# A change to a kernel

A Trainium2 kernel in Tile. Each change is traced through the code before it is run; then its result is given, and at the end why.

## The inputs

From the reference program:

~~~python
D_MODEL = 1024
BATCH = 1
SEQ = 512
DEPTH = 2
N_MIXERS = 4
EXPAND = 2
D_INNER = EXPAND * D_MODEL
EPS = 1e-6
SSD_HEAD_DIM = 64
SSD_HEADS = D_INNER // SSD_HEAD_DIM
SSD_GROUPS = 8
SSD_HPG = SSD_HEADS // SSD_GROUPS
SSD_STATE = 128
SSD_CONV = 5
SSD_CHUNK = 128
SSD_CONV_DIM = D_INNER + 2 * SSD_GROUPS * SSD_STATE
SSD_PROJ = D_INNER + SSD_CONV_DIM + 2 * SSD_HEADS
GLA_HEADS = 4
GLA_DK = D_MODEL // 2 // GLA_HEADS
GLA_DV = D_INNER // GLA_HEADS
GLA_RANK = 16
GLA_NORMALIZER = 16.0
GLA_CHUNK = 64
GLA_QK = GLA_HEADS * GLA_DK
GLA_PROJ = 2 * GLA_QK + 2 * D_INNER + 2 * GLA_RANK
HY_ORDER = 2
HY_SHORT = 3
HY_EMB = 33
HY_BANDS = (HY_EMB - 1) // 2
HY_FFN = 64
HY_INNER = 2
HY_FAST_PCT = 0.3
HY_SLOW_PCT = 1.5
HY_TARGET = 1e-2
HY_PROJ = (HY_ORDER + 2) * D_INNER
HY_FILT = 2 * HY_ORDER * D_INNER
ML_HEADS = 4
ML_DH = D_INNER // ML_HEADS
ML_DK = ML_DH // 2
ML_CONV = 5
ML_CHUNK = 64
ML_PROJ = 3 * D_INNER + 4 * ML_HEADS
DEPTH_2 = 1
CONV_CH = D_MODEL // 2
def setup_inputs(seed=0):
    out = dict(first_inputs(seed))
    for name, value in second_inputs(seed + 1).items():
        if name != "x":
            out[name + "_2"] = value
    return out
def setup_inputs(seed=0):
    import zlib
    import numpy as np
    out = dict(_drawn_inputs(seed))
    spreads = {}
    factors = {'ssd_d': 5.594,
     'ssd_gnorm': 3.005,
     'gla_norm': 3.199,
     'gla_b_gate': 8.0,
     'gla_onorm': 6.421,
     'norm_mix_g_2': 6.617,
     'conv_b_2': 4.364,
     'conv_ln_g_2': 7.59,
     'conv_ln_b_2': 8.0,
     'q_norm_g_2': 8.0,
     'kv_norm_g_2': 8.0,
     'norm_xattn_g_2': 8.0,
     'norm_mem_g_2': 8.0,
     'norm_mlp_g_2': 10.12,
     'final_norm_g_2': 7.969}
    for name, (base, spread) in spreads.items():
        noise = np.random.default_rng([zlib.crc32(name.encode()), seed]).standard_normal(out[name].shape)
        drawn = base * np.exp(spread * noise) if base else spread * noise
        out[name] = jnp.asarray(drawn.astype(out[name].dtype))
    for name, factor in factors.items():
        out[name] = (out[name] * factor).astype(out[name].dtype)
    return out
~~~

## The kernel

This version passes the check below. Parts that the changes do not touch are left out, as marked.

~~~python
import math
import numpy as np
from contextlib import ExitStack, contextmanager
import concourse.bass as bass
import concourse.tile as tile
from concourse import mybir
from concourse.masks import make_identity
from concourse._compat import with_exitstack
F32 = mybir.dt.float32
F32R = mybir.dt.float32r
I32 = mybir.dt.int32
U32 = mybir.dt.uint32
AF = mybir.ActivationFunctionType
ALU = mybir.AluOpType
PSUM = bass.MemoryType.PSUM
DRAM = bass.MemoryType.DRAM
P = 128
S = 512
NT = 4
D = 1024
KD = 8
EPS = 1e-6
BIG = 1.0e30
EARLY = 60
WSP = 4
PMM = 3
class Cols:
    def __init__(self, kb, items):
        self.kb = kb
        self.at = {}
        rows = 0
        for name, ap, n in items:
            self.at[name] = rows
            rows += n
        nt = (rows + P - 1) // P
        self.cols = kb.const.tile([P, nt * P], F32, name="cols")
        self.todo = [[] for _ in range(nt)]
        for name, ap, n in items:
            r = self.at[name]
            d = 0
            while d < n:
                t, o = divmod(r + d, P)
                m = min(n - d, P - o)
                self.todo[t].append((o, m, ap[d : d + m]))
                d += m
    def load(self, tiles=None):
        nc, kb = self.kb.nc, self.kb
        for t, parts in enumerate(self.todo):
            if tiles is not None and t not in tiles:
                continue
            raw = kb.act.tile([P, P], F32, tag="colraw", name="colraw", bufs=2)
            used = max(o + m for o, m, _ in parts)
            for o, m, ap in parts:
                nc.scalar.dma_start(raw[o : o + m], ap)
            ps = kb.psc.tile([P, P], F32, tag="sc", name="colps")
            nc.tensor.transpose(ps[:, :used], raw[:used], kb.ident[:used, :used])
            nc.scalar.copy(self.cols[:, t * P : t * P + used], ps[:, :used])
    def __call__(self, name, i=0):
        c = self.at[name] + i
        return self.cols[:, c : c + 1]
class KB:
    def __init__(self, ctx, tc, I, out):
        self.tc, self.nc, self.I, self.out = tc, tc.nc, I, out
        nc = self.nc
        pool = lambda name, bufs, **k: ctx.enter_context(tc.tile_pool(name=name, bufs=bufs, **k))
        self.const = pool("const", 1)
        self.wraw = pool("wraw", 2)
        self.wsp = pool("wsp", WSP)
        self.act = pool("act", 1)
        self.pmm = pool("pmm", PMM, space=PSUM)
        self.psc = pool("psc", 8 - PMM, space=PSUM)
        self.dram = pool("dram", 1, space=DRAM)
        self.ident = self.const.tile([P, P], F32, name="ident")
        make_identity(nc, self.ident)
        self.ones = self.const.tile([P, P], F32, name="ones")
        nc.gpsimd.memset(self.ones, 1.0)
        self.mhalf = self.const.tile([P, 8], F32, name="mhalf")
        nc.gpsimd.memset(self.mhalf, -0.5)
        self.hT = self.const.tile([P, KD, S], F32, name="hT")
        self.uh = self.const.tile([P, KD, S], F32R, name="uh")
        self.ul = self.const.tile([P, KD, S], F32R, name="ul")
    def chunk_mask(self, pool):
        nc = self.nc
        m = pool.tile([P, S], F32, name="chmask")
        nc.gpsimd.memset(m, 1.0)
        nc.gpsimd.memset(m.rearrange("p (c l) -> p c l", l=P)[:, :, 0:1], 0.0)
        return m
    def early(self):
        return self.tc.high_priority(offset=EARLY)
    @contextmanager
    def later(self, n):
        self.tc.cur_priority += n
        yield
        self.tc.cur_priority -= n
    def load_w(self, src, k):
        raw = self.wraw.tile([P, 2048], F32, tag="w", name="wraw")
        n = src.shape[1]
        v = raw[:, : k * n].rearrange("p (k n) -> p k n", n=n)
        with self.early():
            self.nc.sync.dma_start(v, src.rearrange("(k p) n -> p k n", p=P))
        return v
    def split(self, v):
        nc = self.nc
        k, n = v.shape[1], v.shape[2]
        hi = self.wsp.tile([P, 1024], F32R, tag="wh", name="whi")[:, : k * n].rearrange("p (k n) -> p k n", n=n)
        lo = self.wsp.tile([P, 1024], F32R, tag="wl", name="wlo")[:, : k * n].rearrange("p (k n) -> p k n", n=n)
        with self.early():
            nc.scalar.copy(hi, v)
            nc.vector.tensor_tensor(out=lo, in0=v, in1=hi.bitcast(F32), op=ALU.subtract)
        return hi, lo
    def mm3(self, out, ah, al, bh, bl, start, stop):
        nc = self.nc
        nc.tensor.matmul(out, lhsT=ah, rhs=bh, start=start, stop=False)
        nc.tensor.matmul(out, lhsT=ah, rhs=bl, start=False, stop=False)
        nc.tensor.matmul(out, lhsT=al, rhs=bh, start=False, stop=stop)
    def chan(self, W, c0, m, emit, xh=None, xl=None, k=KD):
        xh = self.uh if xh is None else xh
        xl = self.ul if xl is None else xl
        n = xh.shape[2]
        per = 2048 // (k * P)
        for i0 in range(0, m, per):
            g = min(per, m - i0)
            raw = self.load_w(W[:, c0 + i0 * P : c0 + (i0 + g) * P], k)
            step = max(1, 1024 // (k * P))
            for j0 in range(0, g, step):
                gg = min(step, g - j0)
                hi, lo = self.split(raw[:, :, j0 * P : (j0 + gg) * P])
                for j in range(gg):
                    ps = self.pmm.tile([P, S], F32, tag="mm", name="mmps")
                    for kk in range(k):
                        self.mm3(ps[:, :n], hi[:, kk, j * P : (j + 1) * P], lo[:, kk, j * P : (j + 1) * P],
                                 xh[:, kk, :], xl[:, kk, :], kk == 0, kk == k - 1)
                    emit(i0 + j0 + j, ps[:, :n])
    def tok(self, W, c0, emit, xh=None, xl=None, k=KD, width=256):
        xh = self.uh if xh is None else xh
        xl = self.ul if xl is None else xl
        nt = xh.shape[2] // P
        raw = self.load_w(W[:, c0 : c0 + width], k)
        q = max(1, 1024 // width)
        parts = []
        for k0 in range(0, k, q):
            parts.append(self.split(raw[:, k0 : min(k, k0 + q), :]))
        for t in range(nt):
            ps = self.pmm.tile([P, S], F32, tag="mm", name="mmps")
            for kk in range(k):
                hi, lo = parts[kk // q]
                self.mm3(ps[:, :width], xh[:, kk, t * P : (t + 1) * P], xl[:, kk, t * P : (t + 1) * P],
                         hi[:, kk % q, :], lo[:, kk % q, :], kk == 0, kk == k - 1)
            emit(t, ps[:, :width])
    def hilo(self, hi, lo, src, scale):
        nc = self.nc
        nc.scalar.activation(hi, src, AF.Copy, scale=scale) if not isinstance(scale, float) or scale != 1.0 else nc.scalar.copy(hi, src)
        if isinstance(scale, float) and scale == 1.0:
            nc.vector.tensor_tensor(out=lo, in0=src, in1=hi.bitcast(F32), op=ALU.subtract)
        else:
            nc.vector.scalar_tensor_tensor(out=lo, in0=src, scalar=scale, in1=hi.bitcast(F32),
                                           op0=ALU.mult, op1=ALU.subtract)
    def sums(self, acc):
        nc = self.nc
        n = acc.shape[1] // P
        ps = self.psc.tile([P, NT, 2], F32, tag="sc", name="stps")
        for j in range(n):
            nc.tensor.matmul(ps[:, j, 0:1], lhsT=acc[:, j * P : (j + 1) * P], rhs=self.ones[:, 0:1], start=True, stop=True)
        return ps[:, :n, 0]
    def power(self, dst, src):
        self.nc.gpsimd.tensor_tensor(out=dst, in0=src, in1=self.mhalf[:, : src.shape[1]], op=ALU.pow)
    def rstd_from_sums(self, acc, width, name):
        nc = self.nc
        sm = self.sums(acc)
        n = sm.shape[1]
        ms = self.act.tile([P, n], F32, tag="ms", name="ms", bufs=2)
        nc.vector.tensor_scalar(out=ms, in0=sm, scalar1=1.0 / width, scalar2=EPS, op0=ALU.mult, op1=ALU.add)
        rs = self.const.tile([P, n], F32, name=name)
        self.power(rs, ms)
        return rs
    def row_bcast(self, rs, dst):
        nc = self.nc
        n = rs.shape[1]
        ps = self.psc.tile([P, S], F32, tag="sc", name="rbps")
        for j in range(n):
            nc.tensor.matmul(ps[:, j * P : (j + 1) * P], lhsT=rs[:, j : j + 1].to_broadcast([P, P]), rhs=self.ident,
                             start=True, stop=True)
        nc.scalar.copy(dst, ps[:, : n * P])
    def squares(self, src, acc, first, scale=1.0):
        nc = self.nc
        if first:
            nc.scalar.activation(acc, src, AF.Square, scale=scale)
        else:
            sq = self.act.tile([P, S], F32, tag="sq", name="sq")
            nc.scalar.activation(sq, src, AF.Square, scale=scale)
            nc.vector.tensor_tensor(out=acc, in0=acc, in1=sq, op=ALU.add)
    def norm(self, gname, name):
        acc = self.act.tile([P, S], F32, tag="nacc", name="nacc", bufs=2)
        for k in range(KD):
            self.squares(self.hT[:, k, :], acc, k == 0)
            self.hilo(self.uh[:, k, :], self.ul[:, k, :], self.hT[:, k, :], self.cols(gname, k))
        rs = self.rstd_from_sums(acc, D, name)
        R = self.const.tile([P, S], F32, tag="R", name="R")
        self.row_bcast(rs, R)
        rh = self.const.tile([P, NT], F32, name=name + "h")
        self.nc.vector.tensor_scalar(out=rh, in0=rs, scalar1=0.5, scalar2=None, op0=ALU.mult)
        return rs, rh, R
    def load_x(self, x, gname):
        nc = self.nc
        xr = x.rearrange("(t p) d -> t p d", p=P)
        st = self.const.tile([P, 3, NT], F32, name="xstat")
        xt, xs = [], []
        for t in range(NT):
            a = self.wsp.tile([P, D], F32, tag="wh", name="xt")
            nc.sync.dma_start(a, xr[t])
            xt.append(a)
        for t in range(NT):
            b = self.wsp.tile([P, D], F32, tag="wl", name="xs")
            nc.scalar.activation(b, xt[t], AF.Square, accum_out=st[:, 0, t : t + 1])
            nc.vector.tensor_scalar(out=st[:, 1, t : t + 1], in0=st[:, 0, t : t + 1], scalar1=1.0 / D, scalar2=EPS,
                                    op0=ALU.mult, op1=ALU.add)
            nc.gpsimd.tensor_tensor(out=st[:, 2, t : t + 1], in0=st[:, 1, t : t + 1], in1=self.mhalf[:, 0:1], op=ALU.pow)
            nc.vector.tensor_scalar(out=b, in0=xt[t], scalar1=st[:, 2, t : t + 1], scalar2=None, op0=ALU.mult)
            xs.append(b)
        for k in range(KD):
            ps = self.psc.tile([P, S], F32, tag="sc", name="xps")
            for t in range(NT):
                nc.tensor.transpose(ps[:, t * P : (t + 1) * P], xs[t][:, k * P : (k + 1) * P], self.ident)
            self.hilo(self.uh[:, k, :], self.ul[:, k, :], ps, self.cols(gname, k))
        for k in range(KD):
            ps = self.psc.tile([P, S], F32, tag="sc", name="xps")
            for t in range(NT):
                nc.tensor.transpose(ps[:, t * P : (t + 1) * P], xt[t][:, k * P : (k + 1) * P], self.ident)
            nc.scalar.copy(self.hT[:, k, :], ps)
    def out_proj(self, W, r0, parts):
        nc = self.nc
        ks = [(h, l, i) for h, l in parts for i in range(h.shape[1])]
        k = len(ks)
        per = 2048 // (k * P)
        for i0 in range(0, KD, per):
            raw = self.load_w(W[r0 : r0 + k * P, i0 * P : (i0 + per) * P], k)
            step = 1024 // (k * P)
            for j0 in range(0, per, step):
                hi, lo = self.split(raw[:, :, j0 * P : (j0 + step) * P])
                for j in range(step):
                    m = i0 + j0 + j
                    ps = self.pmm.tile([P, S], F32, tag="mm", name="ops")
                    for kk, (yh, yl, i) in enumerate(ks):
                        self.mm3(ps, hi[:, kk, j * P : (j + 1) * P], lo[:, kk, j * P : (j + 1) * P],
                                 yh[:, i, :], yl[:, i, :], kk == 0, kk == k - 1)
                    nc.vector.tensor_tensor(out=self.hT[:, m, :], in0=ps, in1=self.hT[:, m, :], op=ALU.add)
class SSD:
    G = 8
    def __init__(self, kb):
        self.kb = kb
        self.nc = kb.nc
        I = kb.I
        self.W = I["ssd_w_in"][0]
        self.Wo = I["ssd_w_out"][0]
    def prepare(self, ctx):
        kb, nc = self.kb, self.nc
        pool = lambda name, bufs, **k: ctx.enter_context(kb.tc.tile_pool(name=name, bufs=bufs, **k))
        self.p1 = pool("ssd1", 1)
        self.p2 = pool("ssd2", 2)
        c = self.p1
        self.chmask = kb.chunk_mask(c)
        n = 160 + 32
        self.cw = c.tile([P, n], F32, name="cw")
        a = kb.cols.at["ssd_conv_w"]
        nc.vector.tensor_scalar(out=self.cw, in0=kb.cols.cols[:, a : a + n], scalar1=0.5, scalar2=None, op0=ALU.mult)
    def steps(self):
        kb, nc, I = self.kb, self.nc, self.kb.I
        c = self.p1
        hb = c.tile([64, 2], F32, name="hb")
        nc.scalar.dma_start(hb[:, 0:1], I["ssd_dt_bias"][0].rearrange("d h -> (d h)").unsqueeze(1))
        nc.scalar.dma_start(hb[:, 1:2], I["ssd_a_log"][0].rearrange("d h -> (d h)").unsqueeze(1))
        self.dbc = c.tile([P, 32], F32, name="dbc")
        nc.scalar.dma_start(self.dbc, I["ssd_d"][0].partition_broadcast(P))
        raw = kb.wraw.tile([P, KD, 64], F32, tag="w", name="dtraw")
        nc.sync.dma_start(raw, self.W[:, 6144:6208].rearrange("(k p) n -> p k n", p=P))
        hi, lo = kb.split(raw)
        ps = kb.pmm.tile([64, S], F32, tag="mm", name="dtps")
        for k in range(KD):
            kb.mm3(ps, hi[:, k, :], lo[:, k, :], kb.uh[:, k, :], kb.ul[:, k, :], k == 0, k == KD - 1)
        tg = dict(xd="sa", cum="cbs")
        t = lambda nm: c.tile([64, S], F32, tag=tg.get(nm, "e0"), name=nm, bufs=1 if nm in tg else 5)
        xd, ta, tb, dt, la, cum = t("xd"), t("ta"), t("tb"), t("dt"), t("la"), t("cum")
        nc.scalar.copy(xd, ps)
        nc.scalar.activation(ta, xd, AF.Abs, bias=hb[:, 0:1])
        nc.scalar.activation(ta, ta, AF.Exp, scale=-1.0)
        nc.vector.tensor_scalar(out=dt, in0=xd, scalar1=hb[:, 0:1], scalar2=0.0, op0=ALU.add, op1=ALU.max)
        nc.vector.tensor_scalar(out=tb, in0=ta, scalar1=2.0, scalar2=None, op0=ALU.add)
        nc.vector.reciprocal(tb, tb)
        nc.vector.tensor_tensor(out=ta, in0=ta, in1=tb, op=ALU.mult)
        nc.vector.tensor_tensor(out=tb, in0=ta, in1=ta, op=ALU.mult)
        pl = la
        nc.vector.tensor_scalar(out=pl, in0=tb, scalar1=1.0 / 15, scalar2=None, op0=ALU.mult)
        for k in range(6, 0, -1):
            nc.vector.scalar_tensor_tensor(out=pl, in0=pl, scalar=1.0 / (2 * k + 1), in1=tb, op0=ALU.add, op1=ALU.mult)
        nc.vector.scalar_tensor_tensor(out=pl, in0=pl, scalar=1.0, in1=ta, op0=ALU.add, op1=ALU.mult)
        nc.vector.scalar_tensor_tensor(out=dt, in0=pl, scalar=2.0, in1=dt, op0=ALU.mult, op1=ALU.add)
        ea = c.tile([64, 1], F32, name="ea")
        nc.scalar.activation(ea, hb[:, 1:2], AF.Exp)
        nc.vector.tensor_scalar(out=la, in0=dt, scalar1=ea, scalar2=-1.0, op0=ALU.mult, op1=ALU.mult)
        nc.vector.tensor_tensor_scan(out=cum, data0=self.chmask[:64], data1=la, initial=0.0, op0=ALU.mult, op1=ALU.add)
        tot = c.tile([64, NT], F32, name="tot")
        nc.vector.tensor_copy(tot, cum.rearrange("p (c l) -> p c l", l=P)[:, :, P - 1])
        totb = tot.unsqueeze(2).to_broadcast([64, NT, P])
        v3 = lambda a: a.rearrange("p (c l) -> p c l", l=P)
        nc.vector.tensor_tensor(out=cum[32:64], in0=la[32:64], in1=cum[32:64], op=ALU.subtract)
        nc.vector.tensor_tensor(out=v3(cum)[32:64], in0=v3(cum)[32:64], in1=totb[32:64], op=ALU.add)
        self.cumd = kb.dram.tile([64, S], F32, name="cumd")
        nc.sync.dma_start(self.cumd, cum)
        wt = xd
        nc.vector.tensor_tensor(out=v3(wt), in0=totb, in1=v3(cum), op=ALU.subtract)
        nc.scalar.activation(wt, wt, AF.Exp)
        nc.vector.tensor_tensor(out=wt, in0=wt, in1=dt, op=ALU.mult)
        nc.scalar.activation(ta, cum, AF.Exp)
        et = c.tile([64, NT], F32, name="et")
        nc.scalar.activation(et, tot, AF.Exp)
        nc.vector.tensor_scalar(out=tb, in0=dt, scalar1=1.0e-19, scalar2=None, op0=ALU.max)
        nc.scalar.activation(tb, tb, AF.Ln)
        nc.vector.tensor_tensor(out=tb, in0=tb, in1=cum, op=ALU.subtract)
        outs = []
        for nm, src in (("nlb", tb), ("ec", ta), ("wt", wt)):
            ps = kb.psc.tile([P, NT, 64], F32, tag="sc", name="dtt")
            for j in range(NT):
                nc.tensor.transpose(ps[:, j, :], src[:, j * P : (j + 1) * P], kb.ident[:64, :64])
            o = c.tile([P, NT, 64], F32, name=nm)
            nc.vector.tensor_copy(o, ps)
            outs.append(o)
        self.nlb, self.ec, self.wt = outs
        dg = c.tile([64, NT, 64], F32, name="dg")
        nc.vector.tensor_tensor(out=dg, in0=et.unsqueeze(2).to_broadcast([64, NT, 64]),
                                in1=kb.ident[:64, :64].unsqueeze(1).to_broadcast([64, NT, 64]), op=ALU.mult)
        ps = kb.psc.tile([P, NT, 64], F32, tag="sc", name="etps")
        nc.tensor.matmul(ps, lhsT=kb.ones[:64], rhs=dg, start=True, stop=True)
        self.et = c.tile([P, NT, 64], F32, name="etb")
        nc.vector.tensor_copy(self.et, ps)
    def conv(self, ct, ps, acc):
        kb, nc = self.kb, self.nc
        w = lambda j: self.cw[:, j * 32 + ct : j * 32 + ct + 1]
        xp = self.p2.tile([P, S + 4], F32, tag="xp", name="xp")
        nc.gpsimd.memset(xp[:, 0:2], 0.0)
        nc.gpsimd.memset(xp[:, S + 2 :], 0.0)
        nc.scalar.copy(xp[:, 2 : S + 2], ps)
        nc.scalar.activation(acc, xp[:, 2 : S + 2], AF.Identity, scale=w(2), bias=self.cw[:, 160 + ct : 161 + ct])
        for j in (0, 1, 3, 4):
            nc.vector.scalar_tensor_tensor(out=acc, in0=xp[:, j : j + S], scalar=w(j), in1=acc, op0=ALU.mult, op1=ALU.add)
        th = xp[:, 2 : S + 2]
        nc.scalar.activation(th, acc, AF.Tanh)
        nc.vector.scalar_tensor_tensor(out=acc, in0=th, scalar=1.0, in1=acc, op0=ALU.add, op1=ALU.mult)
    def project_xbc(self, g):
        kb, nc = self.kb, self.nc
        outs = {}
        def xbc(key, ct):
            def f(i, ps):
                o = self.p2.tile([P, S], F32, tag=f"xc{key}{i}", name=f"xc{key}", bufs=1 if key == "x" else 2)
                self.conv(ct + i, ps, o)
                outs[key, i] = o
            return f
        kb.chan(self.W, 2048 + 2048 + 128 * g, 1, xbc("B", 16 + g))
        kb.chan(self.W, 2048 + 3072 + 128 * g, 1, xbc("C", 24 + g))
        kb.chan(self.W, 2048 + 256 * g, 2, xbc("x", 2 * g))
        return dict(g=g, B=outs["B", 0], C=outs["C", 0], x=[outs["x", 0], outs["x", 1]])
    def transposes(self, st):
        kb, nc = self.kb, self.nc
        xt = st["xt"] = self.p2.tile([P, NT, 256], F32, tag="xtok", name="xtok")
        bt = st["bt"] = self.p2.tile([P, NT, P], F32, tag="btok", name="btok", bufs=1)
        for src, dst in ((st["B"], bt), (st["x"][0], xt[:, :, 0:P]), (st["x"][1], xt[:, :, P:])):
            ps = kb.psc.tile([P, NT, P], F32, tag="sc", name="xtp")
            for t in range(NT):
                nc.tensor.transpose(ps[:, t, :], src[:, t * P : (t + 1) * P], kb.ident)
            nc.scalar.copy(dst, ps)
    def project_z(self, st):
        kb, nc = self.kb, self.nc
        zs = st["zs"] = self.p2.tile([P, NT, 256], F32, tag="zs", name="zs")
        def z(t, ps):
            th = self.p2.tile([P, 256], F32, tag="zth", name="zth")
            nc.scalar.activation(th, ps, AF.Tanh, scale=0.5)
            nc.vector.scalar_tensor_tensor(out=zs[:, t, :], in0=th, scalar=1.0, in1=ps, op0=ALU.add, op1=ALU.mult)
        kb.tok(self.W, 256 * st["g"], z)
    def decays(self, st):
        kb, nc = self.kb, self.nc
        h0 = 4 * st["g"]
        st["m"] = []
        for h in range(4):
            es = []
            for d in range(2):
                row = 32 * d + h0 + h
                e = self.p1.tile([P, NT, P], F32, tag=f"e{d}", name="e", bufs=5 if d == 0 else 2)
                nc.sync.dma_start(e.rearrange("p c l -> p (c l)"), self.cumd[row, :].partition_broadcast(P))
                sg = 1 if d == 0 else -1
                nc.gpsimd.affine_select(out=e, in_=e, pattern=[[0, NT], [sg, P]], compare_op=ALU.is_ge, fill=-BIG,
                                        base=0, channel_multiplier=-sg)
                for c in range(NT):
                    nc.scalar.activation(e[:, c, :], e[:, c, :], AF.Exp, bias=self.nlb[:, c, row : row + 1])
                es.append(e)
            nc.vector.tensor_tensor(out=es[0], in0=es[0], in1=es[1], op=ALU.add)
            st["m"].append(es[0])
    def scan_a(self, st):
        kb, nc = self.kb, self.nc
        g, xt, bt, B, C = (st[k] for k in ("g", "xt", "bt", "B", "C"))
        h0 = 4 * g
        h4 = lambda a: a.rearrange("p (h d) -> p h d", d=64)
        cb = kb.psc.tile([P, NT, P], F32, tag="sc", name="cbps")
        for c in range(NT):
            nc.tensor.matmul(cb[:, c, :], lhsT=B[:, c * P : (c + 1) * P], rhs=C[:, c * P : (c + 1) * P], start=True, stop=True)
        cbs = self.p1.tile([P, NT, P], F32, tag="cbs", name="cbs")
        nc.scalar.copy(cbs, cb)
        sa = st["sa"] = self.p1.tile([P, NT, S], F32, tag="sa", name="sa")
        def delta(c, d0, d1):
            xw = self.p2.tile([P, 2, 4, 64], F32, tag="ti", name="xw")
            nd = d1 - d0
            wv = self.wt.rearrange("p c (d h) -> p c d h", d=2)[:, c, d0:d1, h0 : h0 + 4]
            nc.vector.tensor_tensor(out=xw[:, d0:d1], in0=h4(xt[:, c, :]).unsqueeze(1).to_broadcast([P, nd, 4, 64]),
                                    in1=wv.unsqueeze(3).to_broadcast([P, nd, 4, 64]), op=ALU.mult)
            ps = kb.psc.tile([P, 2, 256], F32, tag="sc", name="dsps")
            nc.tensor.matmul(ps[:, d0:d1, :], lhsT=bt[:, c, :], rhs=xw[:, d0:d1], start=True, stop=True)
            return ps
        def carry(dst, src, d, c, ps):
            e = self.et[:, c, 32 * d + h0 : 32 * d + h0 + 4].unsqueeze(2).to_broadcast([P, 4, 64])
            nc.vector.tensor_tensor(out=h4(dst), in0=h4(src), in1=e, op=ALU.mult)
            nc.vector.tensor_tensor(out=dst, in0=ps, in1=dst, op=ALU.add)
        L = lambda c: sa[:, c, 0:256]
# ... lines 421 to 433 left out
    def scan_b(self, st):
        kb, nc = self.kb, self.nc
        g, xt, C, sa, zs, ms = (st[k] for k in ("g", "xt", "C", "sa", "zs", "m"))
        h0 = 4 * g
        h4 = lambda a: a.rearrange("p (h d) -> p h d", d=64)
        ss = self.p2.tile([P, NT], F32, tag="ss", name="ss")
        yg = zs
        for c in range(NT):
            xd = self.p2.tile([P, 256], F32, tag="xd", name="xdsk")
            nc.gpsimd.tensor_tensor(out=h4(xd), in0=h4(xt[:, c, :]),
                                    in1=self.dbc[:, h0 : h0 + 4].unsqueeze(2).to_broadcast([P, 4, 64]), op=ALU.mult)
            d0, d1 = (1 if c == 0 else 0), (1 if c == NT - 1 else 2)
            cs = kb.psc.tile([P, 2, 256], F32, tag="sc", name="csps")
            nc.tensor.matmul(cs[:, d0:d1, :], lhsT=C[:, c * P : (c + 1) * P],
                             rhs=sa[:, c, :].rearrange("p (d n) -> p d n", d=2)[:, d0:d1, :], start=True, stop=True)
            ti = self.p2.tile([P, 2, 256], F32, tag="ti", name="ti")
# ... lines 450 to 456 left out
            yp = kb.psc.tile([P, 256], F32, tag="sc", name="yps")
            for h in range(4):
                nc.tensor.matmul(yp[:, h * 64 : (h + 1) * 64], lhsT=ms[h][:, c, :], rhs=xt[:, c, h * 64 : (h + 1) * 64],
                                 start=True, stop=True)
            y = yg[:, c, :]
# ... lines 462 to 464 left out
        rv = self.p2.tile([P, NT], F32, tag="rv", name="rv")
# ... lines 466 to 469 left out
        yh = self.p2.tile([P, 2, S], F32R, tag="yh", name="yh", bufs=3)
        yl = self.p2.tile([P, 2, S], F32R, tag="yl", name="yl", bufs=3)
        for i in range(2):
            ps = kb.psc.tile([P, S], F32, tag="sc", name="ytp")
# ... lines 474 to 477 left out
    def run(self):
        kb = self.kb
        with ExitStack() as ctx:
            self.prepare(ctx)
            done = []
# ... lines 483 to 495 left out
class GLA:
    def __init__(self, kb):
        self.kb = kb
        self.nc = kb.nc
        self.W = kb.I["gla_w_in"][0]
        self.Wo = kb.I["gla_w_out"][0]
    def prepare(self, ctx):
        kb, nc, I = self.kb, self.nc, self.kb.I
        pool = lambda name, bufs, **k: ctx.enter_context(kb.tc.tile_pool(name=name, bufs=bufs, **k))
        self.p1 = pool("gla1", 1)
        self.p2 = pool("gla2", 2)
        c = self.p1
        self.chmask = kb.chunk_mask(c)
        self.wg = c.tile([32, 2, S], F32, name="wg")
# ... lines 510 to 512 left out
        self.w2 = c.tile([P, P], F32, name="w2")
        nc.vector.tensor_scalar(out=self.w2, in0=kb.ident, scalar1=1.0, scalar2=None, op0=ALU.add)
        self.low = c.tile([P, NT, P], F32, name="low")
# ... lines 516 to 519 left out
        raw = kb.wraw.tile([P, KD, 32], F32, tag="w", name="glraw")
        nc.sync.dma_start(raw, self.W[:, 5120:5152].rearrange("(k p) n -> p k n", p=P))
        hi, lo = kb.split(raw)
        ps = kb.pmm.tile([32, S], F32, tag="mm", name="glps")
        for k in range(KD):
            kb.mm3(ps, hi[:, k, :], lo[:, k, :], kb.uh[:, k, :], kb.ul[:, k, :], k == 0, k == KD - 1)
        self.gl = c.tile([32, S], F32, name="gl")
        nc.vector.tensor_tensor(out=self.gl, in0=ps, in1=self.R[:32], op=ALU.mult)
    def gates(self, h):
# ... lines 529 to 531 left out
        for d in range(2):
            b = kb.cols("gla_b_gate", 4 * d + h)
            ps = kb.psc.tile([P, S], F32, tag="sc", name="lgps")
            nc.tensor.matmul(ps, lhsT=self.wg[:, d, h * P : (h + 1) * P], rhs=self.gl, start=True, stop=True)
            e = self.p1.tile([P, S], F32, tag="lge", name="lge", bufs=1)
# ... lines 537 to 539 left out
            lg = self.p1.tile([P, S], F32, tag="lg", name="lg", bufs=1)
            nc.vector.tensor_scalar(out=lg, in0=ps, scalar1=b, scalar2=0.0, op0=ALU.add, op1=ALU.min)
            nc.vector.tensor_tensor(out=lg, in0=lg, in1=e, op=ALU.subtract)
            cm = self.p1.tile([P, S], F32, tag=f"cm{d}", name="cm")
            nc.vector.tensor_tensor_scan(out=cm, data0=self.chmask, data1=lg, initial=0.0, op0=ALU.mult, op1=ALU.add)
            sm = self.p2.tile([P, 3, NT], F32, tag=f"sm{d}", name="sm")
# ... lines 546 to 559 left out
    def project(self, h):
        kb, nc = self.kb, self.nc
        q = self.p1.tile([P, S], F32, tag="q", name="q")
        k = self.p1.tile([P, S], F32, tag="k", name="k")
        def ev(dst, sc):
            return lambda i, ps: nc.vector.scalar_tensor_tensor(out=dst, in0=ps, scalar=sc, in1=self.R, op0=ALU.mult, op1=ALU.mult)
# ... lines 566 to 569 left out
        for d in range(2):
            for src, sc, dst, nm in ((q, 1.0 / 16, qg, "qg"), (k, -1.0 / 16, kg, "kg")):
                t = self.p1.tile([P, S], F32, tag=f"{nm}{d}", name=nm)
# ... lines 573 to 576 left out
        for d in range(2):
            ps = kb.psc.tile([P, NT, P], F32, tag="sc", name="ktp")
# ... lines 579 to 581 left out
            t = self.p1.tile([P, NT, P], F32, tag=f"kt{d}", name="kt")
            nc.scalar.copy(t[:, cs[0] : cs[-1] + 1, :], ps[:, cs[0] : cs[-1] + 1, :])
            kt.append(t)
        v = self.p2.tile([P, NT, S], F32, tag="v", name="v")
        for j in range(2):
            def vf(t, ps, j=j):
                nc.scalar.activation(v[:, t, 256 * j : 256 * (j + 1)], ps, AF.Copy, scale=self.rs[:, t : t + 1])
            kb.tok(self.W, 1024 + 512 * h + 256 * j, vf)
        return dict(h=h, qg=qg, kg=kg, kt=kt, v=v, ws=ws)
    def project_z(self, st):
        kb, nc = self.kb, self.nc
        h = st["h"]
        zs = self.p1.tile([P, NT, S], F32, tag="zs", name="zs")
        for j in range(2):
            def zf(t, ps, j=j):
                th = self.p2.tile([P, 256], F32, tag="zth", name="zth")
                nc.scalar.activation(th, ps, AF.Tanh, scale=self.rh[:, t : t + 1])
                nc.vector.scalar_tensor_tensor(out=zs[:, t, 256 * j : 256 * (j + 1)], in0=th, scalar=1.0, in1=ps,
                                               op0=ALU.add, op1=ALU.mult)
            kb.tok(self.W, 3072 + 512 * h + 256 * j, zf)
        st["zs"] = zs
    def scan_a(self, st):
# ... lines 604 to 606 left out
        for d in range(2):
            ps = kb.psc.tile([P, NT, P], F32, tag="sc", name="atp")
# ... lines 609 to 612 left out
        att = self.p1.tile([P, NT, P], F32, tag="att", name="att")
        nc.vector.tensor_tensor(out=att, in0=aps[0], in1=self.w2.unsqueeze(1).to_broadcast([P, NT, P]), op=ALU.mult)
        nc.vector.copy_predicated(out=att, mask=self.low.bitcast(U32), data=aps[1])
        T = [{}, {}]
        for i in range(3):
            for d in range(2):
                c, n = (i, i + 1) if d == 0 else (3 - i, 2 - i)
                ps = kb.psc.tile([P, S], F32, tag="sc", name="dsp")
                nc.tensor.matmul(ps, lhsT=kt[d][:, c, :], rhs=v[:, c, :], start=True, stop=True)
                t = self.p1.tile([P, S], F32, tag=f"T{d}{n}", name="T")
# ... lines 623 to 630 left out
    def scan_b(self, st):
        kb, nc = self.kb, self.nc
        qg, v, zs, att, T = (st[n] for n in ("qg", "v", "zs", "att", "T"))
        yg = self.p1.tile([P, NT, S], F32, tag="yg", name="yg")
        for c in range(NT):
            cs = slice(c * P, (c + 1) * P)
            ps = kb.psc.tile([P, S], F32, tag="sc", name="op")
# ... lines 638 to 641 left out
            ss = self.p2.tile([P, 2], F32, tag="ss", name="ss")
            sq = self.p1.tile([P, S], F32, tag="lge", name="sqo", bufs=1)
# ... lines 644 to 650 left out
        for i2 in range(2):
            yh = self.p2.tile([P, 2, S], F32R, tag="yh", name="yh", bufs=2)
            yl = self.p2.tile([P, 2, S], F32R, tag="yl", name="yl", bufs=2)
            for i in range(2):
                ps = kb.psc.tile([P, S], F32, tag="sc", name="ytp")
# ... lines 656 to 661 left out
    def run(self):
        kb = self.kb
        with ExitStack() as ctx:
            self.prepare(ctx)
            parts = None
# ... lines 667 to 674 left out
NEG = -3.0e38
NG1 = 6
def rope_tables(kb):
    nc, I = kb.nc, kb.I
    with kb.tc.tile_pool(name="rope", bufs=1) as pool:
# ... lines 680 to 682 left out
        pos = pool.tile([P, NT], I32, name="pos")
        nc.scalar.dma_start(pos, I["positions_2"][0].rearrange("(t p) -> p t", p=P))
        pf = pool.tile([P, NT], F32, name="posf")
        nc.vector.tensor_copy(pf, pos)
        T = lambda nm: pool.tile(shp, F32, name=nm)
# ... lines 688 to 710 left out
        kb.sin = kb.const.tile(shp, F32, name="rsin")
        kb.cos = kb.const.tile(shp, F32, name="rcos")
# ... lines 713 to 718 left out
class Block:
    def __init__(self, kb):
        self.kb = kb
        self.nc = kb.nc
        self.W = kb.I["w_in_2"][0]
    def prepare(self, ctx):
        kb, nc, I = self.kb, self.nc, self.kb.I
        pool = lambda name, bufs, **k: ctx.enter_context(kb.tc.tile_pool(name=name, bufs=bufs, **k))
        self.pool = pool
        self.p1 = pool("blkP", 1)
        self.cb = self.p1.tile([P, P], F32, name="cbias")
        nc.gpsimd.memset(self.cb, 0.0)
        nc.gpsimd.affine_select(out=self.cb, in_=self.cb, pattern=[[-1, P]], compare_op=ALU.is_ge, fill=NEG,
                                base=0, channel_multiplier=1)
    def enter(self):
        kb, nc = self.kb, self.nc
        acc = [kb.act.tile([P, S], F32, tag="nacc", name="nacc", bufs=2) for _ in range(2)]
# ... lines 736 to 740 left out
        st = kb.const.tile([P, 4, NT], F32, name="enst")
# ... lines 742 to 749 left out
        self.R = kb.const.tile([P, S], F32, tag="R", name="R")
        kb.row_bcast(r2, self.R)
        R1 = kb.act.tile([P, S], F32, tag="nacc", name="R1", bufs=2)
        kb.row_bcast(r1, R1)
        with kb.later(400):
            for k in range(KD):
                nc.vector.scalar_tensor_tensor(out=kb.hT[:, k, :], in0=kb.hT[:, k, :], scalar=kb.cols("final_norm", k),
                                               in1=R1, op0=ALU.mult, op1=ALU.mult)
    def memory(self):
        kb, nc, I = self.kb, self.nc, self.kb.I
        ss = self.pb.tile([P, 4], F32, name="mss")
        mh = self.pb.tile([P, KD, 256], F32R, tag="cl", name="mh")
        ml = self.pb.tile([P, KD, 256], F32R, tag="ch", name="ml")
        mt = []
        for t in range(2):
            m = kb.wraw.tile([P, D], F32, tag="w", name="memt")
            nc.sync.dma_start(m, I["mem_2"][0, t * P : (t + 1) * P, :])
            sq = self.pb.tile([P, D], F32, tag="msq", name="msq")
# ... lines 768 to 773 left out
        for k in range(KD):
            ps = kb.psc.tile([P, 256], F32, tag="sc", name="mtp")
# ... lines 776 to 778 left out
        self.xk = self.pb.tile([P, 4, 256], F32, name="xk")
        self.xv = self.pb.tile([P, 2, S], F32, name="xv")
        W = I["w_xkv_2"][0]
# ... lines 782 to 785 left out
    def conv_in(self, j):
        kb, nc, W = self.kb, self.nc, self.W
        z = self.p1.tile([P, 30 + S], F32, tag="zp", name="zp", bufs=2)
        def fa(i, ps):
            nc.gpsimd.memset(z[:, 0:30], 0.0)
            nc.vector.tensor_tensor(out=z[:, 30:], in0=ps, in1=self.R, op=ALU.mult)
        def fg(i, ps):
            g = self.p1.tile([P, S], F32, tag="cg", name="cg", bufs=2)
            nc.vector.tensor_tensor(out=g, in0=ps, in1=self.R, op=ALU.mult)
            nc.scalar.activation(g, g, AF.Tanh, scale=0.5)
            nc.vector.scalar_tensor_tensor(out=z[:, 30:], in0=g, scalar=1.0, in1=z[:, 30:], op0=ALU.add, op1=ALU.mult)
            self.conv_tile(j, z)
        kb.chan(W, 128 * j, 1, fa)
        kb.chan(W, 512 + 128 * j, 1, fg)
    def project(self):
        kb, nc, I, W = self.kb, self.nc, self.kb.I, self.W
        self.cq = self.pa.tile([P, 3, S], F32, tag="kt", name="cq")
        self.ckv = self.pa.tile([P, 2, S], F32, tag="T0", name="ckv")
        def lat(dst):
            return lambda i, ps: nc.vector.tensor_tensor(out=dst[:, i, :], in0=ps, in1=self.R, op=ALU.mult)
        kb.chan(W, 1024, 3, lat(self.cq))
        kb.chan(W, 1408, 2, lat(self.ckv))
        raw = kb.wraw.tile([P, KD, 32], F32, tag="w", name="krraw")
        nc.sync.dma_start(raw, W[:, 1664:1696].rearrange("(k p) n -> p k n", p=P))
        hi, lo = kb.split(raw)
        ps = kb.pmm.tile([32, S], F32, tag="mm", name="krps")
        for k in range(KD):
            kb.mm3(ps, hi[:, k, :], lo[:, k, :], kb.uh[:, k, :], kb.ul[:, k, :], k == 0, k == KD - 1)
        self.kr = self.pa.tile([32, S], F32, tag="PT", name="kr", bufs=2)
        nc.vector.tensor_tensor(out=self.kr, in0=ps, in1=self.R[:32], op=ALU.mult)
    def gates(self, i0, n):
        kb, nc = self.kb, self.nc
        def f(i, ps):
            if i0 + i < NG1:
                g = self.p1.tile([P, S], F32, tag="gt", name="gt", bufs=NG1)
            else:
                g = self.pb.tile([P, S], F32, tag="gt", name="gt", bufs=16 - NG1)
            nc.vector.tensor_tensor(out=g, in0=ps, in1=self.R, op=ALU.mult)
            nc.scalar.activation(g, g, AF.Tanh, scale=0.5)
            self.gt[i0 + i] = g
        kb.chan(self.W, 1696 + P * i0, n, f)
    def conv_tile(self, j, z):
        kb, nc = self.kb, self.nc
        if j == 0:
            a = kb.cols.at["conv_w_2"]
            self.cw = self.p1.tile([P, 124], F32, name="cw2")
            nc.vector.tensor_scalar(out=self.cw, in0=kb.cols.cols[:, a : a + 124], scalar1=0.5, scalar2=None, op0=ALU.mult)
            self.ca = self.p1.tile([P, 4, S], F32, tag="bigA", name="cacc")
# ... lines 834 to 836 left out
        for i in range(30):
          with kb.later(1500):
            nc.vector.scalar_tensor_tensor(out=acc, in0=z[:, i : i + S], scalar=w(i), in1=acc, op0=ALU.mult, op1=ALU.add)
    def conv_norm(self):
        kb, nc = self.kb, self.nc
        sm = self.p1.tile([P, S], F32, tag="zp", name="csum", bufs=2)
# ... lines 843 to 845 left out
        ps = kb.psc.tile([P, S], F32, tag="sc", name="cmps")
        nc.tensor.matmul(ps, lhsT=kb.ones, rhs=sm, start=True, stop=True)
        acc = kb.act.tile([P, S], F32, tag="nacc", name="nacc", bufs=2)
# ... lines 849 to 853 left out
        R = self.p1.tile([P, S], F32, tag="cg", name="Rln", bufs=2)
        kb.row_bcast(rs, R)
        gb = self.p1.tile([P, 8], F32, name="lngb")
# ... lines 857 to 859 left out
        self.ch = self.pb.tile([P, 4, S], F32R, tag="ch", name="ch")
        self.cl = self.pb.tile([P, 4, S], F32R, tag="cl", name="cl")
        for j in range(4):
            c = self.ca[:, j, :]
            nc.vector.tensor_tensor(out=c, in0=c, in1=R, op=ALU.mult)
            th = self.p1.tile([P, S], F32, tag="zp", name="lnth", bufs=2)
# ... lines 866 to 869 left out
    def latents(self):
        kb, nc, I = self.kb, self.nc, self.kb.I
        def prep(src, n, gname, name):
            acc = kb.act.tile([P, S], F32, tag="nacc", name="nacc", bufs=2)
            h = self.p1.tile([P, 3, S], F32R, tag="oh", name="lath")
            l = self.p1.tile([P, 3, S], F32R, tag="ol", name="latl")
            for i in range(n):
                kb.squares(src[:, i, :], acc, i == 0)
                kb.hilo(h[:, i, :], l[:, i, :], src[:, i, :], kb.cols(gname, i))
            return h, l, kb.rstd_from_sums(acc, 128 * n, name)
        self.qt = self.pa.tile([P, NT, 8, 96], F32, tag="qt", name="qt")
        h, l, rq = prep(self.cq, 3, "q_norm", "rs_q")
        rqs = self.p1.tile([P, NT], F32, name="rqs")
# ... lines 883 to 885 left out
            def f(t, ps, j=j):
                nc.scalar.activation(qf[:, t, 256 * j : 256 * (j + 1)], ps, AF.Copy, scale=rqs[:, t : t + 1])
            kb.tok(I["w_uq_2"][0], 256 * j, f, xh=h, xl=l, k=3)
        h, l, rk = prep(self.ckv, 2, "kv_norm", "rs_kv")
        self.kt = self.pa.tile([P, NT, 8, 96], F32, tag="kt", name="kt")
        self.vt = self.pa.tile([P, NT, 8, 64], F32, tag="vt", name="vt")
        for j in range(4):
            def f(t, ps, j=j):
                pv = ps.rearrange("p (h d) -> p h d", d=128)
                nc.scalar.activation(self.kt[:, t, 2 * j : 2 * j + 2, 0:64], pv[:, :, 0:64], AF.Copy, scale=rk[:, t : t + 1])
                nc.scalar.activation(self.vt[:, t, 2 * j : 2 * j + 2, :], pv[:, :, 64:128], AF.Copy, scale=rk[:, t : t + 1])
            kb.tok(I["w_ukv_2"][0], 256 * j, f, xh=h, xl=l, k=2)
        ps = kb.psc.tile([P, NT, 32], F32, tag="sc", name="krtp")
        for t in range(NT):
            nc.tensor.transpose(ps[:, t, :], self.kr[:, t * P : (t + 1) * P], kb.ident[:32, :32])
        krt = self.pa.tile([P, NT, 32], F32, name="krt")
        nc.vector.tensor_copy(krt, ps)
        kro = self.pa.tile([P, NT, 32], F32, name="kro")
        tm = self.pa.tile([P, NT, 16], F32, name="krtm")
# ... lines 905 to 917 left out
        w = [self.pa.tile(shp, F32, tag=f"T{i}", name="rw") for i in range(3)]
# ... lines 919 to 925 left out
    def softmax(self, ps, n, dst):
        nc = self.nc
        mx = self.p1.tile([P, 3], F32, tag="smx", name="smx", bufs=4)
        nc.vector.tensor_reduce(out=mx[:, 0:1], in_=ps, axis=mybir.AxisListType.X, op=ALU.max, negate=True)
        nc.scalar.activation(dst, ps, AF.Exp, bias=mx[:, 0:1], accum_out=mx[:, 1:2])
        nc.vector.reciprocal(mx[:, 2:3], mx[:, 1:2])
        nc.vector.tensor_scalar(out=dst, in0=dst, scalar1=mx[:, 2:3], scalar2=None, op0=ALU.mult)
    def attend(self):
        kb, nc = self.kb, self.nc
        self.oh = self.p1.tile([P, 4, S], F32R, tag="oh", name="oh")
        self.ol = self.p1.tile([P, 4, S], F32R, tag="ol", name="ol")
        for hp in range(4):
            op = kb.psc.tile([P, S], F32, tag="sc", name="ops")
            for hh in range(2):
                h = 2 * hp + hh
                T = []
                for src, nm in ((self.qt, "qT"), (self.kt, "kT")):
                    ps = kb.psc.tile([96, S], F32, tag="sc", name="qtp")
                    for t in range(NT):
                        nc.tensor.transpose(ps[:, t * P : (t + 1) * P], src[:, t, h, :], kb.ident)
                    d = self.pa.tile([96, S], F32, tag=f"T{2 * (h % 2) + len(T)}", name=nm)
# ... lines 947 to 949 left out
                for i in range(NT):
                    n = (i + 1) * P
                    ps = kb.psc.tile([P, S], F32, tag="sc", name="scp")
                    nc.tensor.matmul(ps[:, :n], lhsT=T[0][:, i * P : (i + 1) * P], rhs=T[1][:, :n], start=True, stop=True)
                    nc.vector.tensor_tensor(out=ps[:, i * P : n], in0=ps[:, i * P : n], in1=self.cb, op=ALU.add)
                    pb = self.pa.tile([P, n], F32, tag=f"P{i}", name="P")
                    self.softmax(ps[:, :n], n, pb)
                    pbs.append(pb)
                for j in range(NT):
                    ps = kb.psc.tile([P, S], F32, tag="sc", name="ptp")
                    for i in range(j, NT):
                        nc.tensor.transpose(ps[:, i * P : (i + 1) * P], pbs[i][:, j * P : (j + 1) * P], kb.ident)
                    pt = self.pa.tile([P, S], F32, tag="PT", name="PT", bufs=2)
# ... lines 963 to 967 left out
        kb, nc, I = self.kb, self.nc, self.kb.I
        mh, ml = kb.uh, kb.ul
        def fc(i, ps):
            g = self.gt[i]
            nc.vector.scalar_tensor_tensor(out=g, in0=g, scalar=1.0, in1=ps, op0=ALU.add, op1=ALU.mult)
        def fm(i, ps):
            g = self.gt[8 + i]
            nc.vector.scalar_tensor_tensor(out=g, in0=g, scalar=1.0, in1=ps, op0=ALU.add, op1=ALU.mult)
            nc.gpsimd.tensor_tensor(out=g, in0=g, in1=self.gt[i], op=ALU.add)
            kb.hilo(mh[:, i, :], ml[:, i, :], g, 0.5)
# ... lines 978 to 980 left out
    def cross(self):
        kb, nc, I = self.kb, self.nc, self.kb.I
        _, _, R = kb.norm("norm_xattn", "rs_x")
        xq = self.pb.tile([P, 4, S], F32, tag="ch", name="xq")
        kb.chan(I["w_xq_2"][0], 0, 4, lambda i, ps: nc.vector.scalar_tensor_tensor(
            out=xq[:, i, :], in0=ps, scalar=128.0 ** -0.5, in1=R, op0=ALU.mult, op1=ALU.mult))
        oh = self.p1.tile([P, 4, S], F32R, tag="oh", name="xoh")
        ol = self.p1.tile([P, 4, S], F32R, tag="ol", name="xol")
        for h in range(4):
            pt = [kb.psc.tile([P, S], F32, tag="sc", name="xptp") for _ in range(2)]
            for i in range(NT):
                ps = kb.psc.tile([P, 256], F32, tag="sc", name="xsp")
                nc.tensor.matmul(ps, lhsT=xq[:, h, i * P : (i + 1) * P], rhs=self.xk[:, h, :], start=True, stop=True)
                pb = self.pb.tile([P, 256], F32, tag="xP", name="xP", bufs=2)
# ... lines 995 to 997 left out
            op = kb.pmm.tile([P, S], F32, tag="mm", name="xop")
            for j in range(2):
                ptS = self.pb.tile([P, S], F32, tag="gt", name="xPT", bufs=16 - NG1)
# ... lines 1001 to 1004 left out
    def mlp(self):
        kb, nc, I = self.kb, self.nc, self.kb.I
        rs, _, _ = kb.norm("norm_mlp", "rs_m")
        r2 = self.pc.tile([P, NT], F32, name="r2")
        nc.vector.tensor_tensor(out=r2, in0=rs, in1=rs, op=ALU.mult)
        ht = self.pc.tile([P, NT, D], F32, name="ht")
        fg = self.pc.tile([P, D], F32, name="fg")
        nc.scalar.dma_start(fg, I["final_norm_g_2"].partition_broadcast(P))
        for t in range(NT):
            for q in range(2):
                ps = kb.psc.tile([P, S], F32, tag="sc", name="htp")
# ... lines 1016 to 1019 left out
        def up(q):
            fh = self.pc.tile([P, KD, S], F32R, tag="fh", name="ffh", bufs=2)
            fl = self.pc.tile([P, KD, S], F32R, tag="fl", name="ffl", bufs=2)
            def f(i, ps):
                r = self.pc.tile([P, S], F32, tag="rl", name="rl", bufs=2)
                nc.scalar.activation(r, ps, AF.Relu)
                nc.vector.tensor_tensor(out=r, in0=r, in1=r, op=ALU.mult)
                kb.hilo(fh[:, i, :], fl[:, i, :], r, 1.0)
            kb.chan(W1, 1024 * q, KD, f)
            return fh, fl
        def down(q, ff):
            for n in range(4):
                def f(t, ps, n=n):
                    o = ht[:, t, 256 * n : 256 * (n + 1)]
                    nc.vector.scalar_tensor_tensor(out=o, in0=ps, scalar=r2[:, t : t + 1], in1=o, op0=ALU.mult, op1=ALU.add)
                    if q == 3 and n == 3:
                        self.finish(t, ht, fg)
                kb.tok(W2[1024 * q : 1024 * (q + 1), :], 256 * n, f, xh=ff[0], xl=ff[1])
# ... lines 1038 to 1044 left out
    def finish(self, t, ht, fg):
        kb, nc = self.kb, self.nc
        ss = self.pc.tile([P, 2], F32, tag="fss", name="fss", bufs=2)
        sq = self.pc.tile([P, D], F32, tag="rl", name="fsq", bufs=2)
        nc.scalar.activation(sq, ht[:, t, :], AF.Square, accum_out=ss[:, 0:1])
        nc.vector.tensor_scalar(out=ss[:, 0:1], in0=ss[:, 0:1], scalar1=1.0 / D, scalar2=EPS, op0=ALU.mult, op1=ALU.add)
        nc.gpsimd.tensor_tensor(out=ss[:, 1:2], in0=ss[:, 0:1], in1=kb.mhalf[:, 0:1], op=ALU.pow)
        nc.vector.scalar_tensor_tensor(out=ht[:, t, :], in0=ht[:, t, :], scalar=ss[:, 1:2], in1=fg, op0=ALU.mult, op1=ALU.mult)
        nc.sync.dma_start(kb.out[t * P : (t + 1) * P, :], ht[:, t, :])
    def run(self):
        kb = self.kb
        with ExitStack() as ctx:
            self.prepare(ctx)
            self.gt = {}
            with ExitStack() as cx:
                self.pa = cx.enter_context(kb.tc.tile_pool(name="blkA", bufs=1))
# ... lines 1061 to 1069 left out
            self.pb = ctx.enter_context(kb.tc.tile_pool(name="blkB", bufs=1))
# ... lines 1071 to 1075 left out
        with ExitStack() as ctx:
            self.pc = ctx.enter_context(kb.tc.tile_pool(name="blkC", bufs=1))
            self.mlp()
def rows(ap):
    return ap.rearrange("(t p) -> t p", p=P)
@with_exitstack
def kernel_body(ctx: ExitStack, tc: tile.TileContext, I: dict, out: bass.AP):
# ... lines 1083 to 1108 left out
    kb.gg = kb.const.tile([P, KD], F32, name="gg")
# ... lines 1110 to 1114 left out
_INS = ["x", "ssd_norm", "ssd_w_in", "ssd_conv_w", "ssd_conv_b", "ssd_dt_bias", "ssd_a_log", "ssd_d", "ssd_gnorm",
# ... lines 1116 to 1119 left out
def kernel(**inputs):
    import concourse.bacc as _bacc
    from concourse.bass_utils import run_bass_kernel_spmd as _run
    nc = _bacc.Bacc("TRN2", target_bir_lowering=False, num_devices=1)
    arrays, aps = {}, {}
    for name in _INS:
        a = np.ascontiguousarray(inputs[name])
        arrays[f"in_{name}_dram"] = a
        aps[name] = nc.dram_tensor(f"in_{name}_dram", a.shape, mybir.dt.from_np(a.dtype), kind="ExternalInput").ap()
    out = nc.dram_tensor("out_0_dram", (S, D), F32, kind="ExternalOutput").ap()
    with tile.TileContext(nc, schedule_with_timeline_sim=True) as tc:
        kernel_body(tc, aps, out)
    r = _run(nc, [arrays], core_ids=[0])
    return r.results[0]["out_0_dram"].reshape(1, S, D)
~~~

## The check

Each version is built for the chip and then run in the instruction-level simulator with its race detector on. The run must end, and the outputs must be finite and agree with the reference within bounds. A version can fail by a data race, a semaphore race, a deadlock, NaN or inf, wrong values, a read of memory that it has not written, or a refusal by the build. The simulator fills memory that was never written with NaN and refuses most reads of bytes that still belong to an earlier tile. Tile gives a tile its slot at its first write; tiles of one tag take their slots in the order in which the code first writes them, while other ready work may be reordered; a deadlock over slots is found when the kernel is built. The race detector takes semaphore waits and drains, with what follows from them, as order. Queue order serves between TensorE's matmuls and transposes, except in the row-tile case below; on another engine it does not order a compute instruction's write after an earlier compute instruction's read, whatever the distance. It also counts as data races, when nothing orders them, two engines on one PSUM bank and 32-partition quadrant, reads included; two matmuls from different row tiles of one tiling mode into one bank and quadrant; and two Pool instructions in which different Q7 cores both read or both write the same 16 partitions, the cores being counted from each operand's start partition. A wait on an engine's compute instruction covers its earlier compute instructions. Most reads of SBUF or PSUM bytes last written under another tensor's name are refused, padding included.

## Change 1, to the kernel above

~~~diff
--- before.py
+++ after.py
@@ -22,7 +22,7 @@
 EPS = 1e-6
 BIG = 1.0e30
 EARLY = 60
-WSP = 4
+WSP = 3
 PMM = 3
 class Cols:
     def __init__(self, kb, items):
@@ -201,16 +201,19 @@
         self.nc.vector.tensor_scalar(out=rh, in0=rs, scalar1=0.5, scalar2=None, op0=ALU.mult)
         return rs, rh, R
     def load_x(self, x, gname):
+        with self.tc.tile_pool(name="xin", bufs=1) as pool:
+            self._load_x(x, gname, pool)
+    def _load_x(self, x, gname, pool):
         nc = self.nc
         xr = x.rearrange("(t p) d -> t p d", p=P)
         st = self.const.tile([P, 3, NT], F32, name="xstat")
         xt, xs = [], []
         for t in range(NT):
-            a = self.wsp.tile([P, D], F32, tag="wh", name="xt")
+            a = pool.tile([P, D], F32, name=f"xt{t}")
             nc.sync.dma_start(a, xr[t])
             xt.append(a)
         for t in range(NT):
-            b = self.wsp.tile([P, D], F32, tag="wl", name="xs")
+            b = pool.tile([P, D], F32, name=f"xs{t}")
             nc.scalar.activation(b, xt[t], AF.Square, accum_out=st[:, 0, t : t + 1])
             nc.vector.tensor_scalar(out=st[:, 1, t : t + 1], in0=st[:, 0, t : t + 1], scalar1=1.0 / D, scalar2=EPS,
                                     op0=ALU.mult, op1=ALU.add)
~~~

### Trace

1. The diff, hunk by hunk.
 - `WSP = 4` becomes 3. Pool `wsp` has tags "wh" and "wl", [P,1024] 4-byte slots of 4096 B per partition, now three per tag.
 - `load_x` becomes a wrapper that opens SBUF pool "xin" with bufs=1 and calls `_load_x(x, gname, pool)`.
 - `a` moves from `wsp` tag "wh" to xin tiles xt0..xt3; `b` moves from tag "wl" to xs0..xs3. All are [P,1024] F32. PSUM tags, indices and arithmetic are unchanged.

2. Do the eight xin tiles get eight slots, or do the loop tiles share one? They carry a name and no tag, in a bufs=1 pool. If the four `a` tiles shared one slot, xt1's DMA would wait for the last read of xt0, which is the second transpose group. That group's first PSUM tile also needs xt1, so it would deadlock. The key is how an untagged named tile is keyed. `SSD.steps` has `o = c.tile([P, NT, 64], F32, name=nm)` with c bufs=1 and nm = nlb, ec, wt, then `self.nlb, self.ec, self.wt = outs`. All three are read later: `decays` reads nlb and `delta` reads wt for every g. One shared slot could not serve them, so distinct names give distinct slots. The names xt0..xt3 and xs0..xs3 are distinct, giving eight slots.

3. Data in `_load_x`. For t=0, `nc.sync.dma_start(a, xr[t])` writes all 1024 columns of xt0. The Square activation reads it and writes all of xs0, and `tensor_scalar(out=b, in0=xt[t], ...)` overwrites xs0 with x times rstd. t=2 and t=3 do the same in their own tiles. For k=0 the transposes read columns 0:128 of xs0..xs3; for k=7 they read columns 896:1024. The second loop reads xt0..xt3 in the same ranges. Every byte read was written under that name, each tile has one slot, and no tile is replaced while live. The write of xs by ScalarE and then VectorE is a cross-engine dependency that receives a generated wait.

4. Lifetime: is any xin tile used after the with block closes? The lists `xt` and `xs` are local and nothing is returned. The results go to `self.uh`, `self.ul` and `self.hT`, and the statistics to `st`, all in `self.const`. A later pool on the same bytes first writes after the release, which depends on all accessors, including the last transposes on TensorE. These do not depend on a later pool, so no cycle arises there.

5. Three wsp slots in `chan`. With k=8: per = 2048//1024 = 2 and step = 1, so one hi/lo pair is live per output tile. The first three pairs take slots 0, 1, 2; the fourth takes slot 0 after the first pair's 24 matmuls. Those matmuls need only the pair, xh/xl and a `pmm` slot, and `emit` frees that slot without the fourth pair.

6. Three slots in `tok`, where pairs stay live together. With width=256, q = 4. For k=8, k0 = 0 and 4 give two pairs, held over t=0..3; k=3 and k=2 give one. Two is at most three. The next `tok` takes slot 2 for its first pair and slot 0 for its second, the latter after the first call's last t. The first call already holds both its pairs and can finish. `load_w` bounds k*n by 2048 and each full piece holds 1024 columns, so the printed defaults never need a third live pair.

7. Remaining users. `out_proj` with k=4 has per=4, step=2, one pair. The `dtraw`, `glraw` and `krraw` splits are [P,8,64] or [P,8,32], one pair each, read immediately by their matmul loops. Could high priority let a later split take the slot an earlier one needs? First writes of a tag follow code order, so it cannot overtake. WSP has no other printed use.

8. Space. Steady use drops by 2*4096 = 8192 B. xin adds 32768 B, a net +24576 B while it is open. The SSD pools are opened in `SSD.prepare`. yh and yl alone take 3*4096*2 = 24576 B there, with xtok 8192, zs 8192, sa 8192 and the e0 slots 10240 more. Thus that phase exceeds the xin phase, if xin is closed by then. The caller is left out, so this placement is not visible.

9. Operands. Transposes still take F32 SBUF inputs at partition 0 into F32 PSUM. The `hilo` sources are unchanged. VectorE, ScalarE and Pool operands begin in the same quadrant as before, and no PSUM bank use changes.

10. Weighing. No fault follows from the printed lines. The riskiest new access is the late read `xt[t][:, k * P : (k + 1) * P]` in the second transpose loop, across four tiles of a bufs=1 pool; `name=f"xt{t}"` closes it by giving each its own slot. The tightest count is two live pairs in `tok` against three slots. The forecast is that this version should pass, with slight doubt left by the hidden caller.

Verdict before the run: it passes the check (chance of passing: 93 in 100).

### Result

The version passed the check.

## Why change 1 passed

A near version deadlocked:

~~~text
DeadlockException: Deadlock detected!
Tile xp_450 (needed by I-451, InstMemset from kernel.py::339) is waiting for a slot of tag 'xp' (without tag= or offset=, a tile's tag is its name) of pool 'ssd2' (bufs=2); all of that tag's slots are held by xp_364, xp_407.
Tile xt_101 (needed by I-102, InstDMACopy from kernel.py::210) is waiting for a slot of tag 'wh' of pool 'wsp' (bufs=3); all of that tag's slots are held by xt_95, xt_97, xt_99.
Tile wraw_418 (needed by I-419, InstDMACopy from kernel.py::100) is waiting for a slot of tag 'w' of pool 'wraw' (bufs=2); all of that tag's slots are held by wraw_332, wraw_375.
[cut]
~~~

From that version to this one:

~~~diff
--- before.py
+++ after.py
@@ -202,4 +202,7 @@
         return rs, rh, R
     def load_x(self, x, gname):
+        with self.tc.tile_pool(name="xin", bufs=1) as pool:
+            self._load_x(x, gname, pool)
+    def _load_x(self, x, gname, pool):
         nc = self.nc
         xr = x.rearrange("(t p) d -> t p d", p=P)
@@ -207,9 +210,9 @@
         xt, xs = [], []
         for t in range(NT):
-            a = self.wsp.tile([P, D], F32, tag="wh", name="xt")
+            a = pool.tile([P, D], F32, name=f"xt{t}")
             nc.sync.dma_start(a, xr[t])
             xt.append(a)
         for t in range(NT):
-            b = self.wsp.tile([P, D], F32, tag="wl", name="xs")
+            b = pool.tile([P, D], F32, name=f"xs{t}")
             nc.scalar.activation(b, xt[t], AF.Square, accum_out=st[:, 0, t : t + 1])
             nc.vector.tensor_scalar(out=st[:, 1, t : t + 1], in0=st[:, 0, t : t + 1], scalar1=1.0 / D, scalar2=EPS,
~~~

`_load_x` needs four `xt` and four `xs` tiles live together. The k=0 transposes read `xs[0]` to `xs[3]`, and `xt[0]` to `xt[3]` are read again by the second transpose loop, through k=7. With WSP = 3, tag "wh" has three slots. In the near version `xt_95`, `xt_97` and `xt_99` hold them. The fourth, `xt_101`, waits for a slot, yet none is released before the second loop, which comes behind the first loop's need for `xs[3]`, made from that fourth tile. That is a cycle. Tag "wl" has the same shortage, four `xs` against three, although the printed part of the message does not name it.

In this version `name=f"xt{t}"` and `name=f"xs{t}"` give eight names in pool "xin". The deciding rule is in the message: "without tag= or offset=, a tile's tag is its name". With bufs=1 each name therefore has its own slot. The WSP = 4 kernel was protected by exactly four slots per tag. The printed default callers of `split` keep at most two pairs live, in `tok`, so three slots serve them. The waits on `xp` and `wraw` are likely downstream of the same cycle, since the message is cut.

On a chip. No chip run of this version is shown, and a pass in the simulator leaves that open.

The trace in hindsight. Step 2 decided it: it inferred from `o = c.tile([P, NT, 64], F32, name=nm)` that distinct names give distinct slots, and the message now states that rule. Step 6 closed the cost of WSP = 3: width 256 gives q = 4, hence two pairs for k=8 and one for k=3 or k=2. The recount in step 8 holds: 8*4096 - 2*4096 = 24576 B net. The trace never said that four live `xt` tiles would not fit three "wh" slots, the reason the move is needed. Its open doubt, space for "xin" under the left-out caller, is settled for the build by the pass.

To carry over. When a pool's bufs is lowered, count for each tag the most tiles live together in every user. Where loop tiles move to a bufs=1 pool without a tag, check that their names differ per iteration.
